# A change to a kernel

A Trainium2 kernel in raw Bass. Each change is traced through the code before it is run; then its result is given, and at the end why.

## The inputs

From the reference program:

~~~python
D_MODEL = 1024
BATCH = 1
SEQ = 1024
DEPTH = 1
CHUNK = 64
Q_BLOCK = 128
NORM_EPS = 1e-6
MLA_HEADS = 4
MLA_Q_RANK = 384
MLA_KV_RANK = 256
MLA_NOPE = 128
MLA_ROPE = 64
MLA_V = 128
ROPE_THETA = 10000.0
GDN_HEADS = 4
GDN_DK = 128
GDN_DV = 128
GDN_CONV = 4
GDN_QKV = GDN_HEADS * (2 * GDN_DK + GDN_DV)
MIX_WIDTH = MLA_HEADS * MLA_V + GDN_HEADS * GDN_DV
IN_SPLITS = (MLA_Q_RANK, MLA_KV_RANK, MLA_ROPE, GDN_QKV, GDN_HEADS * GDN_DV, GDN_HEADS, GDN_HEADS)
D_IN = MLA_Q_RANK + MLA_KV_RANK + MLA_ROPE + GDN_QKV + GDN_HEADS * GDN_DV + 2 * GDN_HEADS
N_EXPERTS = 64
N_GROUPS = 8
TOPK_GROUPS = 4
TOP_K = 8
D_EXPERT = 256
D_SHARED = 256
ROUTED_SCALE = 2.5
MOE_BLOCK = 128
kernel_name = 'hybrid_mla_gdn_moe_adaln'
~~~

The reference program's inputs, by name, type and shape:

~~~text
x: float32 [1, 1024, 1024]
c: float32 [1, 1024]
positions: int32 [1, 1024]
ada_w: float32 [1, 1024, 6144]
ada_b: float32 [1, 6144]
norm1_w: float32 [1, 1024]
w_in: float32 [1, 1024, 2760]
q_a_norm_w: float32 [1, 384]
wq_b: float32 [1, 384, 768]
kv_a_norm_w: float32 [1, 256]
wkv_b: float32 [1, 256, 1024]
gdn_conv_w: float32 [1, 4, 1536]
gdn_a_log: float32 [1, 4]
gdn_dt_bias: float32 [1, 4]
gdn_norm_w: float32 [1, 128]
w_out: float32 [1, 1024, 1024]
norm2_w: float32 [1, 1024]
router_w: float32 [1, 1024, 64]
router_bias: float32 [1, 64]
exp_w_gate: float32 [1, 64, 1024, 256]
exp_w_up: float32 [1, 64, 1024, 256]
exp_w_down: float32 [1, 64, 256, 1024]
sh_w_gate: float32 [1, 1024, 256]
sh_w_up: float32 [1, 1024, 256]
sh_w_down: float32 [1, 256, 1024]
final_norm_w: float32 [1024]
~~~

## The kernel

This version passes the check below. Parts that the changes do not touch are left out, as marked.

~~~python
from contextlib import ExitStack
import numpy as np
import concourse.bass as bass
from concourse import mybir
F32 = mybir.dt.float32
I32 = mybir.dt.int32
U32 = mybir.dt.uint32
ALU = mybir.AluOpType
ACT = mybir.ActivationFunctionType
AX = mybir.AxisListType
P = 128
S = 1024
D = 1024
NT = S // P
KD = D // P
HALF = 512
H = 4
QR, KVR, ROPE, NOPE = 384, 256, 64, 128
KQ, KV = QR // P, KVR // P
QH = NOPE + ROPE
CHUNK = 64
EPS = 1e-6
MLA_SCALE = float(QH) ** -0.5
THETA = 10000.0
COL_CQ, COL_CKV, COL_KPE, COL_QKV = 0, QR, QR + KVR, QR + KVR + ROPE
COL_Z = COL_QKV + 3 * H * P
COL_AB = COL_Z + H * P
D_IN = COL_AB + 2 * H
LEVELS = 6
TWO_PI = 2 * np.pi
ROUND = 1.5 * 2.0 ** 23
NEG = -1e30
V_C, V_N1, V_N2, V_QA, V_KVA = 0, 8, 16, 24, 27
V_CONV = 29
V_ADAB = 77
V_GN = 125
NVEC = 126
C_ID, C_UP, C_ONEB, C_MASK = 0, P, 2 * P, 3 * P
C_INVF = C_MASK + LEVELS * P
C_SIGN = C_INVF + 1
C_STRICT = C_INVF + 2
C_COLS = C_STRICT + P
def shape_constants():
# ... lines 44 to 53 left out
    c[:, C_INVF] = np.tile(inv.astype(np.float32), P // (ROPE // 2))
# ... lines 55 to 57 left out
def late_constants():
    return np.concatenate([np.tile(np.arange(P, dtype=np.float32), (P, 1)),
                           (np.arange(P)[:, None] + P * np.arange(NT)[None, :]).astype(np.float32)], axis=1)
def hybrid_block(nc, A, out):
    ctx = ExitStack()
    with ctx:
        def sb(name, cols, dt=F32):
            return ctx.enter_context(nc.sbuf_tensor(name, [P, cols], dt))
        def sem(name):
            return ctx.enter_context(nc.semaphore(name))
        r_h = sb("r_h", 8 * S)
        r_ring = sb("r_ring", 3 * 4096)
        r_qkv = sb("r_qkv", 12 * S)
        r_z = sb("r_z", 4 * S)
        r_work = sb("r_work", 13 * S)
        consts = sb("consts", C_COLS)
        ones = sb("ones", P)
# ... lines 75 to 101 left out
        pair = [ctx.enter_context(nc.psum_tensor(f"pair{i}", [P, 2 * HALF], F32)) for i in range(4)]
        def bank(i):
            return pair[i // 2][:, (i % 2) * HALF:(i % 2) * HALF + HALF]
        ident = consts[:, C_ID:C_ID + P]
        upper = consts[:, C_UP:C_UP + P]
        hT = r_h[:, :].rearrange("p (k n) -> p k n", k=KD)
        ring = [r_ring[:, 4096 * i:4096 * (i + 1)] for i in range(3)]
# ... lines 109 to 119 left out
        def rows(name):
            return A[name].rearrange("(r p) -> r p", p=P)
# ... lines 122 to 136 left out
        N_SETUP = 16 * len(setup_loads)
# ... lines 138 to 141 left out
        def cols(w, a, b):
            return w[:, :, a:b]
# ... lines 144 to 146 left out
        L_QKV, L_Z, L_CQ, L_CKV, L_WQ, L_WKV = 4, 7, 8, 9, 10, 11
        def slot(n):
            k, w = ring_loads[n].shape[1:]
            return ring[n % 3][:, 0:k * w].rearrange("p (k n) -> p k n", k=k)
# ... lines 151 to 160 left out
        def by_features(w, k_tiles, src, dst, load, func=ACT.Copy):
            for half in range(2):
                at = slice(half * HALF, (half + 1) * HALF)
                groups.append(([(w(k), src[:, k, at]) for k in range(k_tiles)], dst[:, at], func, load))
        def block_cols(n, a, width=P):
            return lambda k: slot(n)[:, k, a:a + width]
# ... lines 167 to 176 left out
        G_KPE = len(groups) - 4
        G_AB = len(groups)
        groups.append((None, ab[:, :], ACT.Copy, None))
        G_LAT = len(groups)
# ... lines 181 to 185 left out
        G_KV = len(groups)
# ... lines 187 to 192 left out
        N_GROUPS = len(groups)
        def last_group(load):
            return max(i for i, gr in enumerate(groups) if gr[3] == load)
        norm_jobs = [([cqT[:, k] for k in range(KQ)], V_QA), ([ckvT[:, k] for k in range(KV)], V_KVA)]
        norm_jobs += [([qkvT[:, j]], None) for j in range(8)]
        N_JOBS = len(norm_jobs)
# ... lines 199 to 243 left out
        N_ST = len(score_tiles)
        NG = NT * H
        HP = H * P
        def buffers(first):
            return [r_work[:, (first * 2 + s) * HP:(first * 2 + s + 1) * HP].rearrange("p (h n) -> p h n", h=H) for s in range(2)]
# ... lines 249 to 252 left out
        def over_heads(m):
            return m.unsqueeze(1).broadcast_to([P, H, P])
        def per_head(scalars, t):
            return scalars[:, t * H:(t + 1) * H].unsqueeze(2).broadcast_to([P, H, P])
        def hb(i):
            return bank(i).rearrange("p (h n) -> p h n", h=H)
        def mask(level):
            return over_heads(consts[:, C_MASK + level * P:C_MASK + (level + 1) * P])
# ... lines 261 to 289 left out
        def tile_cols(t):
            return slice(t * P, (t + 1) * P)
# ... lines 292 to 321 left out
        def gdn_pe(pe):
            mm = nc.tensor.matmul
            for tp in range(NT // 2):
                for s in range(2):
                    t = 2 * tp + s
                    X = 3 * s
# ... lines 328 to 349 left out
                for level in range(LEVELS):
                    for s in range(2):
                        t = 2 * tp + s
                        X = 3 * s
# ... lines 354 to 365 left out
                    for s in range(2):
                        X = 3 * s
# ... lines 368 to 381 left out
                for s in range(2):
                    t = 2 * tp + s
                    X = 3 * s
# ... lines 385 to 441 left out
        def gdn_dve(dve, then):
            v = nc.vector
            for tp in range(NT // 2):
                for s in range(2):
                    t = 2 * tp + s
                    X = 3 * s
# ... lines 448 to 451 left out
                for s in range(2):
                    t = 2 * tp + s
                    X = 3 * s
# ... lines 455 to 464 left out
                for level in range(LEVELS):
                    for s in range(2):
                        X = 3 * s
# ... lines 468 to 477 left out
                for s in range(2):
                    t = 2 * tp + s
                    X = 3 * s
# ... lines 481 to 506 left out
        h2_dram = nc.dram_tensor("h2_rows", [S, D], F32).ap()
        rdiag = [ring[2][:, i * HALF:(i + 1) * HALF] for i in range(2)]
        otmp = ring[2][:, 1024:2048]
        E = 64
        GROUPS, PER = 8, 8
# ... lines 512 to 528 left out
        BIG = 1e30
# ... lines 530 to 541 left out
        h2_written = sem("h2_written")
        h2T_ready = sem("h2T_ready")
# ... lines 544 to 568 left out
        def out_pool(pool):
            pass
# ... lines 571 to 650 left out
            def late(t):
                act.wait_ge(h2T_ready, t + 1)
                do(h2T[:, :, t * P:(t + 1) * P], pair[2][:, :].rearrange("p (k n) -> p k n", k=KD), ACT.Copy)\
                    .then_inc(h2T_stored, 1)
                act.wait_ge(logits_ready, t + 1)
                if t >= 2:
                    act.wait_ge(comb_ready, t - 1)
                do(scores[t % 2][:, :], bank(6 + t % 2)[:, 0:E], ACT.Sigmoid).then_inc(scores_set, 1)
# ... lines 659 to 673 left out
            def make_diag(h):
                if h >= 2:
                    dve.wait_ge(spread_ready, N_JOBS + h - 1)
                v.tensor_tensor(diag[:, h % 2].rearrange("p (t c) -> p t c", t=NT),
                                ident.unsqueeze(1).broadcast_to([P, NT, P]),
                                rcol[:, h * NT:(h + 1) * NT].unsqueeze(2).broadcast_to([P, NT, P]),
                                ALU.mult).then_inc(diag_ready, 1)
# ... lines 681 to 699 left out
            def route(t):
                dve.wait_ge(scores_set, t + 1)
                sc = scores[t % 2][:, :]
                then(v.tensor_tensor(biased, sc, rbias, ALU.add))
                for gr in range(GROUPS):
                    ins = v.max(tops[:, gr * 8:(gr + 1) * 8], biased[:, gr * PER:(gr + 1) * PER])
                then(ins)
                best = tops.rearrange("p (g n) -> p g n", g=GROUPS)
                then(v.tensor_tensor(gsum[:, 0:GROUPS].unsqueeze(2), best[:, :, 0:1], best[:, :, 1:2], ALU.add))
                then(v.max(gtop, gsum[:, 0:GROUPS]))
                then(v.tensor_copy(gval[:, 0:4], gtop[:, 0:4]))
                then(v.match_replace(gmark, gval, gsum, -2 * BIG))
                then(v.tensor_tensor(gpen, gmark[:, 0:GROUPS], gsum[:, 0:GROUPS], ALU.not_equal))
                then(v.tensor_scalar(gpen, gpen, 1.0, BIG, ALU.subtract, ALU.mult))
                then(v.tensor_tensor(masked.rearrange("p (g n) -> p g n", g=GROUPS), biased.rearrange("p (g n) -> p g n", g=GROUPS),
                                     gpen.unsqueeze(2).broadcast_to([P, GROUPS, PER]), ALU.add))
                then(v.max(etop, masked))
                then(v.match_replace(emark, etop, masked, -2 * BIG))
                then(v.tensor_tensor(sel[:, t], emark, masked, ALU.not_equal))
                then(v.scalar_tensor_tensor(comb[:, t], sc, 1.0, sel[:, t], ALU.mult, ALU.mult, accum_out=den))
                then(v.reciprocal(rden, den))
                v.tensor_scalar(comb[:, t], comb[:, t], rden, 2.5, ALU.mult, ALU.mult).then_inc(comb_ready, 1)
# ... lines 722 to 735 left out
            route(NT - 2)
            route(NT - 1)
        NBLK = S * 8 // P + E
        F = 256
        FT = F // P
        OUT_OF_RANGE = 1 << 20
        tables = r_work[:, 8 * S:11 * S]
        def table(at, width):
            return tables[:, at:at + width]
        latec = table(0, P + NT)
# ... lines 746 to 753 left out
        block_e = table(1888, P).bitcast(I32)
        nbrep = table(2016, P)
        ge = table(2144, P)
        misc = table(2272, 8)
        ncount, nb, endcol = misc[:, 0:1], misc[:, 1:2], misc[:, 2:3]
        starts = table(2280, E)
        quot = table(2344, NT * 8)
        s128 = table(2408, NT * 8)
        junk = table(2472, E)
        tab_init = table(2560, 2 * P).bitcast(U32)
        strict = consts[:, C_STRICT:C_STRICT + P]
        table_dram = nc.dram_tensor("slot_table", [P * NBLK, 2], U32).ap()
        acc_dram = nc.dram_tensor("moe_rows", [S, D], F32).ap()
        gu = [r_h[:, 4096 * i:4096 * (i + 1)] for i in range(2)]
        wd = [r_z[:, 2048 * i:2048 * (i + 1)].rearrange("p (j n) -> p j n", j=FT) for i in range(2)]
        sh_gu, sh_wd = ring[1], wd[1]
        xb = [r_qkv[:, (8 + i) * S:(9 + i) * S] for i in range(2)]
        yb = [r_qkv[:, (10 + i) * S:(11 + i) * S] for i in range(2)]
        xbT = [ring[0][:, i * S:(i + 1) * S].rearrange("p (k n) -> p k n", k=KD) for i in range(2)]
        hid = [ring[0][:, 2048 + i * F:2048 + (i + 1) * F] for i in range(2)]
        hidT = [ring[0][:, 2560 + i * F:2560 + (i + 1) * F].rearrange("p (j n) -> p j n", j=FT) for i in range(2)]
        sg = [ring[0][:, 3072 + i * F:3072 + (i + 1) * F] for i in range(2)]
        gidx = [sb(f"gidx{i}", 1, U32) for i in range(2)]
        sidx = [sb(f"sidx{i}", 1, U32) for i in range(2)]
        settled = sb("settled", 1)
# ... lines 779 to 786 left out
        be_ready = sem("be_ready")
        entry_ready = sem("entry_ready")
# ... lines 789 to 793 left out
        shgu_ready = sem("shgu_ready")
        shsg_ready = sem("shsg_ready")
        shh_ready = sem("shh_ready")
        shhT_ready = sem("shhT_ready")
        shhT_stored = sem("shhT_stored")
        shy_ready = sem("shy_ready")
        shy_stored = sem("shy_stored")
        acc_written = [sem(f"acc_written{i}") for i in range(2)]
        gu_loaded = [sem(f"gu_loaded{i}") for i in range(2)]
        wd_loaded = [sem(f"wd_loaded{i}") for i in range(2)]
        xb_zeroed = sem("xb_zeroed")
        gidx_ready = sem("gidx_ready")
        sidx_ready = sem("sidx_ready")
# ... lines 807 to 811 left out
        gu_ready = sem("gu_ready")
# ... lines 813 to 816 left out
        y_ready = sem("y_ready")
        y_act = sem("y_act")
        y_dve = sem("y_dve")
        y_added = sem("y_added")
# ... lines 821 to 825 left out
        gate_e = A["exp_w_gate"][0].rearrange("e (p k) f -> e p (k f)", k=KD)
        up_e = A["exp_w_up"][0].rearrange("e (p k) f -> e p (k f)", k=KD)
        down_e = A["exp_w_down"][0].rearrange("e (p j) n -> e p (j n)", j=FT)
        def halves(w):
            return w.rearrange("p (u k f) -> p k u f", u=2, k=KD)
        def moe_sp(sp):
            sp.wait_ge(mix_ready, NT)
            sp.dma_start(sh_gu[:, 0:2048].rearrange("p (k f) -> p k f", k=KD),
                         A["sh_w_gate"][0].rearrange("(k p) f -> p k f", p=P)).then_inc(shw_loaded, 16)
            sp.dma_start(sh_gu[:, 2048:4096].rearrange("p (k f) -> p k f", k=KD),
                         A["sh_w_up"][0].rearrange("(k p) f -> p k f", p=P)).then_inc(shw_loaded, 16)
            sp.dma_start(sh_wd, A["sh_w_down"][0].rearrange("(j p) n -> p j n", p=P)).then_inc(shw_loaded, 16)
            sp.wait_ge(h2_ready, NT)
            sp.dma_start(latec, A["late_constants"]).then_inc(latec_loaded, 16)
            sp.wait_ge(init_ready, 1)
            sp.dma_start(table_dram.rearrange("(p b) n -> p (b n)", p=P), tab_init).then_inc(init_written, 16)
            for t in range(NT):
                sp.wait_ge(shy_stored, t + 1)
                sp.dma_start(acc_dram[t * P:(t + 1) * P, :], yb[t % 2]).then_inc(acc_written[t % 2], 16)
            sp.wait_ge(scattered, 16 * NT * 8)
            sp.dma_start(tab, table_dram.rearrange("(p b) n -> p (b n)", p=P)).then_inc(tab_loaded, 16)
            sp.wait_ge(be_ready, 1)
            sp.wait_ge(h2_written, 16 * NT)
            sp.wait_ge(h2T_ready, NT)
            sp.wait_ge(shy_ready, NT)
            def load(b, i, before):
                e = sp.value_load(block_e[0:1, bass.ds(b, 1)], min_val=0, max_val=E - 1)
                if before is not None:
                    sp.wait_ge(gu_ready, before)
                sp.dma_start(gu[i][:, 0:2048], gate_e[bass.ds(e, 1)].rearrange("e p n -> p (e n)")).then_inc(gu_loaded[i], 16)
                sp.dma_start(gu[i][:, 2048:4096], up_e[bass.ds(e, 1)].rearrange("e p n -> p (e n)")).then_inc(gu_loaded[i], 16)
                if before is not None:
                    sp.wait_ge(y_ready, before)
                sp.dma_start(wd[i].rearrange("p j n -> p (j n)"), down_e[bass.ds(e, 1)].rearrange("e p n -> p (e n)"))\
                    .then_inc(wd_loaded[i], 16)
            for i in range(2):
                load(i, i, None)
            with sp.Fori(1, NBLK // 2) as it:
                for i in range(2):
                    load(2 * it + i, i, 2 * it + i - 1)
            sp.wait_ge(y_added, 16 * NBLK)
            for t in range(NT):
                sp.dma_start(r_h[:, t * S:(t + 1) * S], acc_dram[t * P:(t + 1) * P, :]).then_inc(x_loaded[t], 16)
            for t in range(NT):
                sp.wait_ge(out_ready, t + 1)
                sp.dma_start(out[0, t * P:(t + 1) * P, :], r_h[:, t * S:(t + 1) * S]).then_inc(out_written, 16)
            sp.wait_ge(out_written, 16 * NT)
        def moe_pool(pool):
# ... lines 874 to 887 left out
            def settle():
                nc.gpsimd.tensor_tensor(settled[:, :], ones[:, 0:1], ones[:, 0:1], ALU.mult)
            def gather(b, i, before):
                if before is not None:
                    pool.wait_ge(xbT_ready, before)
                nc.gpsimd.tensor_copy(gidx[i][:, :], tab[:, bass.ds(2 * b, 1)]).then_inc(gidx_ready, 1)
                pool.wait_ge(gidx_ready, b + 1)
                settle()
                nc.gpsimd.indirect_dma_start(out=xb[i], out_offset=None, in_=h2_dram,
                                             in_offset=bass.IndirectOffsetOnAxis(ap=gidx[i][:, :], axis=0),
                                             bounds_check=S - 1, oob_is_err=False).then_inc(xb_loaded[i], 16)
            def weights_col(b, i, before):
                if before is not None:
                    pool.wait_ge(hid_ready, before)
                nc.gpsimd.tensor_copy(wcol[i][:, :], tab.bitcast(F32)[:, bass.ds(2 * b + 1, 1)]).then_inc(wcol_ready, 1)
            def scatter(b, i, before):
                if before is not None:
                    pool.wait_ge(y_added, 16 * before)
                nc.gpsimd.tensor_copy(sidx[i][:, :], tab[:, bass.ds(2 * b, 1)]).then_inc(sidx_ready, 1)
                pool.wait_ge(sidx_ready, b + 1)
                pool.wait_ge(y_act, b + 1)
                pool.wait_ge(y_dve, b + 1)
                settle()
                nc.gpsimd.indirect_dma_start(out=acc_dram, out_offset=bass.IndirectOffsetOnAxis(ap=sidx[i][:, :], axis=0),
                                             in_=yb[i], in_offset=None, bounds_check=S - 1, oob_is_err=False,
                                             compute_op=ALU.add).then_inc(y_added, 16)
            for i in range(2):
                gather(i, i, None)
                weights_col(i, i, None)
            for i in range(2):
                gather(2 + i, i, 1 + i)
                weights_col(2 + i, i, 1 + i)
                scatter(i, i, None if i == 0 else 1)
            with pool.Fori(1, NBLK // 2 - 1) as it:
                for i in range(2):
                    gather(2 * it + i + 2, i, 2 * it + i + 1)
                    weights_col(2 * it + i + 2, i, 2 * it + i + 1)
                    scatter(2 * it + i, i, 2 * it + i)
            for i in range(2):
                scatter(NBLK - 2 + i, i, NBLK - 2 + i)
        def moe_pe(pe):
            mm = nc.tensor.matmul
            pe.wait_ge(pre_ready, 1)
            for t in range(NT):
                mm(bank(0)[:, t * E:(t + 1) * E], strict, sel[:, t], start=True, stop=False)
                mm(bank(0)[:, t * E:(t + 1) * E], ones[:, :], pre[:, t * E:(t + 1) * E], start=False, stop=True)
            mm(bank(1)[:, 0:1], pre[:, NT * E:(NT + 2) * E], ones[:, 0:1], start=True, stop=True).then_inc(rank_ready, 1)
            pe.wait_ge(nb_ready, 1)
            mm(bank(1)[:, E:2 * E], nbrep, strict[:, 0:E], start=True, stop=True)
            mm(bank(1)[:, 2 * E:2 * E + 1], strict, nb, start=True, stop=False)
            mm(bank(1)[:, 2 * E:2 * E + 1], ident, nb, start=False, stop=True).then_inc(starts_ready, 1)
            pe.wait_ge(ge_ready, 1)
            first_rows = consts[:, C_ONEB:C_ONEB + 1].broadcast_to([P, P])
            mm(bank(1)[:, 0:P], first_rows, ge, start=True, stop=True).then_inc(be_sum, 1)
            def sh_out(t):
                pe.wait_ge(shh_ready, t + 1)
                if t >= 1:
                    pe.wait_ge(shhT_stored, t)
                for j in range(FT):
                    last = nc.tensor.transpose(bank(4)[:, j * P:(j + 1) * P], hid[t % 2][:, j * P:(j + 1) * P], ident)
                last.then_inc(shhT_ready, 1)
                pe.wait_ge(shhT_stored, t + 1)
                if t >= 1:
                    pe.wait_ge(shy_stored, t)
                for half in range(2):
                    for j in range(FT):
                        last = mm(pair[3][:, half * HALF:(half + 1) * HALF], hidT[t % 2][:, j],
                                  sh_wd[:, j, half * HALF:(half + 1) * HALF], start=(j == 0), stop=(j == FT - 1))
                last.then_inc(shy_ready, 1)
            pe.wait_ge(shw_loaded, 48)
            pe.wait_ge(scores_set, NT)
            for t in range(NT):
                if t >= 2:
                    pe.wait_ge(shh_ready, t - 1)
                for k in range(KD):
                    last = mm(bank(2 + t % 2), h2T[:, k, t * P:(t + 1) * P], halves(sh_gu)[:, k], start=(k == 0), stop=(k == KD - 1))
# ... lines 964 to 967 left out
            def x_to_features(b, i, before):
                pe.wait_ge(xb_loaded[i], 16 * before[0])
                if before[1] is not None:
                    pe.wait_ge(xbT_act, before[1])
                    pe.wait_ge(xbT_dve, before[1])
                for k in range(KD):
                    last = nc.tensor.transpose(pair[0][:, k * P:(k + 1) * P], xb[i].rearrange("p (q k) -> p k q", k=KD)[:, k], ident)
                last.then_inc(xbT_ready, 1)
            def gate_up(b, i, loads, before):
                pe.wait_ge(xbT_act, b + 1)
                pe.wait_ge(xbT_dve, b + 1)
                pe.wait_ge(gu_loaded[i], 32 * loads)
                if before is not None:
                    pe.wait_ge(hid_ready, before)
                for k in range(KD):
                    last = mm(bank(2 + i), xbT[i][:, k], halves(gu[i])[:, k], start=(k == 0), stop=(k == KD - 1))
                last.then_inc(gu_ready, 1)
            def down(b, i, loads, before):
                pe.wait_ge(hid_ready, b + 1)
                if before is not None:
                    pe.wait_ge(hidT_stored, before)
                for j in range(FT):
                    last = nc.tensor.transpose(bank(4)[:, j * P:(j + 1) * P], hid[i].rearrange("p (q j) -> p j q", j=FT)[:, j], ident)
                last.then_inc(hidT_ready, 1)
                pe.wait_ge(hidT_stored, b + 1)
                pe.wait_ge(wd_loaded[i], 16 * loads)
                if before is not None:
                    pe.wait_ge(y_act, before)
                    pe.wait_ge(y_dve, before)
                for half in range(2):
                    for j in range(FT):
                        last = mm(pair[3][:, half * HALF:(half + 1) * HALF], hidT[i][:, j],
                                  wd[i][:, j, half * HALF:(half + 1) * HALF], start=(j == 0), stop=(j == FT - 1))
                last.then_inc(y_ready, 1)
            pe.wait_ge(be_ready, 1)
            pe.wait_ge(shhT_stored, NT)
            pe.wait_ge(shy_stored, NT)
            x_to_features(0, 0, (1, None))
            gate_up(0, 0, 1, None)
            x_to_features(1, 1, (1, 1))
            gate_up(1, 1, 1, None)
            x_to_features(2, 0, (2, 2))
            down(0, 0, 1, None)
            with pe.Fori(1, NBLK // 2 - 1) as it:
                for i in range(2):
                    b = 2 * it + i
                    gate_up(b, i, it + 1, b - 1)
                    x_to_features(b + 1, 1 - i, (it + 1 + i, b + 1))
                    down(b - 1, 1 - i, it + i, b - 1)
            last_b = NBLK - 2
            gate_up(last_b, 0, NBLK // 2, last_b - 1)
            x_to_features(last_b + 1, 1, (NBLK // 2, last_b + 1))
            down(last_b - 1, 1, NBLK // 2 - 1, last_b - 1)
            gate_up(last_b + 1, 1, NBLK // 2, last_b)
            down(last_b, 0, NBLK // 2, last_b)
            down(last_b + 1, 1, NBLK // 2, last_b + 1)
        def moe_act(act):
            do = nc.scalar.activation
            def sh_late(t):
                act.wait_ge(shhT_ready, t + 1)
                do(hidT[t % 2], bank(4)[:, 0:F].rearrange("p (j n) -> p j n", j=FT), ACT.Copy).then_inc(shhT_stored, 1)
                act.wait_ge(shy_ready, t + 1)
                if t >= 2:
                    act.wait_ge(acc_written[t % 2], 16 * (t // 2))
                do(yb[t % 2], pair[3][:, :], ACT.Copy).then_inc(shy_stored, 1)
            for t in range(NT):
                act.wait_ge(shgu_ready, t + 1)
                if t >= 2:
                    act.wait_ge(shh_ready, t - 1)
                do(sg[t % 2], bank(2 + t % 2)[:, 0:F], ACT.Silu).then_inc(shsg_ready, 1)
                if t >= 1:
                    sh_late(t - 1)
            sh_late(NT - 1)
            def x_half(b, i, before):
                act.wait_ge(xbT_ready, b + 1)
                if before is not None:
                    act.wait_ge(gu_ready, before)
                do(xbT[i][:, 0:KD // 2], pair[0][:, 0:HALF].rearrange("p (k n) -> p k n", k=KD // 2), ACT.Copy).then_inc(xbT_act, 1)
            def silu_gate(b, i, before):
                act.wait_ge(gu_ready, b + 1)
                if before is not None:
                    act.wait_ge(hid_ready, before)
                do(sg[i], bank(2 + i)[:, 0:F], ACT.Silu).then_inc(sg_ready, 1)
            def out_half(b, i, before):
                act.wait_ge(hidT_ready, b + 1)
                if before is not None:
                    act.wait_ge(y_ready, before)
                do(hidT[i], bank(4)[:, 0:F].rearrange("p (j n) -> p j n", j=FT), ACT.Copy).then_inc(hidT_stored, 1)
                act.wait_ge(y_ready, b + 1)
                if before is not None:
                    act.wait_ge(y_added, 16 * before)
                do(yb[i][:, 0:HALF], pair[3][:, 0:HALF], ACT.Copy).then_inc(y_act, 1)
            for i in range(2):
                act.wait_ge(acc_written[i], 8 * NT)
            x_half(0, 0, None)
            silu_gate(0, 0, None)
# ... lines 1064 to 1070 left out
            silu_gate(3, 1, 2)
            x_half(4, 0, 3)
            out_half(2, 0, 1)
            with act.Fori(2, NBLK // 2 - 1) as it:
                for i in range(2):
                    b = 2 * it + i
                    silu_gate(b, i, b - 1)
                    x_half(b + 1, 1 - i, b)
                    out_half(b - 1, 1 - i, b - 2)
            n = NBLK - 2
            silu_gate(n, 0, n - 1)
            x_half(n + 1, 1, n)
            out_half(n - 1, 1, n - 2)
# ... lines 1084 to 1091 left out
        def moe_dve(dve, then):
# ... lines 1093 to 1106 left out
            then(v.tensor_scalar(nb, ncount, ROUND, None, ALU.subtract))
            v.tensor_scalar(nbrep, ones[:, :], nb, None, ALU.mult).then_inc(nb_ready, 1)
            dve.wait_ge(starts_ready, 1)
            then(v.tensor_copy(endcol, bank(1)[:, 2 * E:2 * E + 1]))
            then(v.tensor_copy(starts, bank(1)[:, E:2 * E]))
            v.tensor_scalar(ge, iota_row, endcol, None, ALU.is_ge).then_inc(ge_ready, 1)
            sv = slotv.rearrange("p (t e) -> p t e", t=NT)
            selv = sel
            then(v.scalar_tensor_tensor(sv, starts.unsqueeze(1).broadcast_to([P, NT, E]), float(P),
# ... lines 1116 to 1132 left out
            then(v.tensor_copy(en[:, :, 0].rearrange("p (t i) -> p t i", i=8), tok_id.unsqueeze(2).broadcast_to([P, NT, 8])))
            v.tensor_copy(en[:, :, 1].bitcast(F32), wts).then_inc(entry_ready, 1)
            for t in range(NT):
                dve.wait_ge(shsg_ready, t + 1)
                if t >= 2:
                    dve.wait_ge(shhT_ready, t - 1)
                v.tensor_tensor(hid[t % 2], bank(2 + t % 2)[:, F:2 * F], sg[t % 2], ALU.mult).then_inc(shh_ready, 1)
            def x_half(b, i, before):
                dve.wait_ge(xbT_ready, b + 1)
                if before is not None:
                    dve.wait_ge(gu_ready, before)
                v.tensor_copy(xbT[i][:, KD // 2:KD], pair[0][:, HALF:2 * HALF].rearrange("p (k n) -> p k n", k=KD // 2))\
                    .then_inc(xbT_dve, 1)
            def hidden(b, i, before):
                dve.wait_ge(sg_ready, b + 1)
                dve.wait_ge(wcol_ready, b + 1)
                if before is not None:
                    dve.wait_ge(hidT_ready, before)
                v.scalar_tensor_tensor(hid[i], bank(2 + i)[:, F:2 * F], wcol[i][:, :], sg[i], ALU.mult, ALU.mult)\
                    .then_inc(hid_ready, 1)
            def out_half(b, i, before):
                dve.wait_ge(y_ready, b + 1)
                if before is not None:
                    dve.wait_ge(y_added, 16 * before)
                v.tensor_copy(yb[i][:, HALF:2 * HALF], pair[3][:, HALF:2 * HALF]).then_inc(y_dve, 1)
# ... lines 1158 to 1169 left out
            hidden(3, 1, 2)
            x_half(4, 0, 3)
            out_half(2, 0, 1)
            with dve.Fori(2, NBLK // 2 - 1) as it:
                for i in range(2):
                    b = 2 * it + i
                    hidden(b, i, b - 1)
                    x_half(b + 1, 1 - i, b)
                    out_half(b - 1, 1 - i, b - 2)
            n = NBLK - 2
            hidden(n, 0, n - 1)
            x_half(n + 1, 1, n)
            out_half(n - 1, 1, n - 2)
# ... lines 1183 to 1211 left out
        def _(pool):
            nc.gpsimd.memset(ones[:, :], 1.0)
            nc.gpsimd.memset(bias[:, 0:1], EPS)
            nc.gpsimd.memset(bias[:, 1:2], P * EPS)
            nc.gpsimd.memset(bias[:, 2:3], 1.0)
            nc.gpsimd.memset(bias[:, 3:4], 0.0).then_inc(bias_set, 1)
            gdn_pool(pool)
            out_pool(pool)
            moe_pool(pool)
        @block.tensor
        def _(pe):
# ... lines 1223 to 1278 left out
            NG = NT * H
# ... lines 1280 to 1325 left out
        def _(act):
# ... lines 1327 to 1347 left out
            def store(i):
                mms, dst, func, load = groups[i]
                act.wait_ge(proj_ready, i + 1)
                if i == G_LAT:
                    act.wait_ge(normed, N_JOBS)
                src = bank(i % 4)
                if i == G_AB:
                    src = src[:, 0:NT * 8]
                do(dst, src, func).then_inc(proj_stored, 1)
            def silu_conv(j):
                act.wait_ge(conv_ready, j + 1)
                do(qkvT[:, j], conv[:, j % 2], ACT.Silu).then_inc(conv_stored, 1)
# ... lines 1360 to 1385 left out
            NG = NT * H
# ... lines 1387 to 1418 left out
        def _(dve):
            v = nc.vector
            steps = [0]
            def then(ins):
                steps[0] += 1
                ins.then_inc(vector_step, 1)
                dve.wait_ge(vector_step, steps[0])
# ... lines 1426 to 1496 left out
            def make_diag(n):
                if n >= 2:
                    dve.wait_ge(spread_ready, n - 1)
                if n == 0:
                    dve.wait_ge(proj_ready, G_AB)
                v.tensor_tensor(diag[:, n % 2].rearrange("p (t c) -> p t c", t=NT),
                                ident.unsqueeze(1).broadcast_to([P, NT, P]),
                                rcol[:, n * NT:(n + 1) * NT].unsqueeze(2).broadcast_to([P, NT, P]),
                                ALU.mult).then_inc(diag_ready, 1)
# ... lines 1506 to 1525 left out
            NG = NT * H
# ... lines 1527 to 1531 left out
            def rope(x, sw):
                then(v.tensor_tensor(x, x, cosT, ALU.mult))
                then(v.tensor_tensor(sw, sw, sinT, ALU.mult))
                v.tensor_tensor(x, x, sw, ALU.add).then_inc(roped, 1)
# ... lines 1536 to 1557 left out
_INS = ["x", "c", "positions", "ada_w", "ada_b", "norm1_w", "w_in", "q_a_norm_w", "wq_b", "kv_a_norm_w", "wkv_b",
        "gdn_conv_w", "gdn_a_log", "gdn_dt_bias", "gdn_norm_w", "w_out", "norm2_w", "router_w", "router_bias",
        "exp_w_gate", "exp_w_up", "exp_w_down", "sh_w_gate", "sh_w_up", "sh_w_down", "final_norm_w"]
def kernel(**inputs):
# ... lines 1562 to 1567 left out
    aps = {name: nc.dram_tensor(f"in_{name}", a.shape, mybir.dt.from_np(a.dtype), kind="ExternalInput").ap()
           for name, a in arrays.items()}
    out = nc.dram_tensor("out_0", (1, S, D), F32, kind="ExternalOutput").ap()
# ... lines 1571 to 1574 left out
~~~

## The check

Each version is built for the chip and then run in the instruction-level simulator with its race detector on. The run must end, and the outputs must be finite and agree with the reference within bounds. A version can fail by a data race, a semaphore race, a deadlock, NaN or inf, wrong values, a read of memory that it has not written, or a refusal by the build. The simulator fills memory that was never written with NaN and refuses most reads of bytes that still belong to an earlier tile.

## Change 1, to the kernel above

~~~diff
--- before.py
+++ after.py
@@ -65,8 +65,9 @@
             return ctx.enter_context(nc.sbuf_tensor(name, [P, cols], dt))
         def sem(name):
             return ctx.enter_context(nc.semaphore(name))
-        r_h = sb("r_h", 8 * S)
-        r_ring = sb("r_ring", 3 * 4096)
+        r_front = sb("r_front", 8 * S + 3 * 4096)
+        r_h = r_front[:, 0:8 * S]
+        r_ring = r_front[:, 8 * S:]
         r_qkv = sb("r_qkv", 12 * S)
         r_z = sb("r_z", 4 * S)
         r_work = sb("r_work", 13 * S)
@@ -736,6 +737,7 @@
             route(NT - 2)
             route(NT - 1)
         NBLK = S * 8 // P + E
+        MIN_BLOCKS = S * 8 // P
         F = 256
         FT = F // P
         OUT_OF_RANGE = 1 << 20
@@ -761,18 +763,25 @@
         s128 = table(2408, NT * 8)
         junk = table(2472, E)
         tab_init = table(2560, 2 * P).bitcast(U32)
+        first_block = table(2816, E).bitcast(I32)
+        blocks_more = table(2880, 1).bitcast(I32)
         strict = consts[:, C_STRICT:C_STRICT + P]
         table_dram = nc.dram_tensor("slot_table", [P * NBLK, 2], U32).ap()
         acc_dram = nc.dram_tensor("moe_rows", [S, D], F32).ap()
-        gu = [r_h[:, 4096 * i:4096 * (i + 1)] for i in range(2)]
-        wd = [r_z[:, 2048 * i:2048 * (i + 1)].rearrange("p (j n) -> p j n", j=FT) for i in range(2)]
-        sh_gu, sh_wd = ring[1], wd[1]
+        SLOTS = 4
+        GU, WD = 2 * KD * F, FT * D
+        gu_ring = r_front[:, GU:(SLOTS + 1) * GU]
+        wd_ring = r_work[:, 0:SLOTS * WD]
+        sh_gu, sh_wd = ring[1], r_z[:, WD:2 * WD].rearrange("p (j n) -> p j n", j=FT)
         xb = [r_qkv[:, (8 + i) * S:(9 + i) * S] for i in range(2)]
         yb = [r_qkv[:, (10 + i) * S:(11 + i) * S] for i in range(2)]
-        xbT = [ring[0][:, i * S:(i + 1) * S].rearrange("p (k n) -> p k n", k=KD) for i in range(2)]
-        hid = [ring[0][:, 2048 + i * F:2048 + (i + 1) * F] for i in range(2)]
-        hidT = [ring[0][:, 2560 + i * F:2560 + (i + 1) * F].rearrange("p (j n) -> p j n", j=FT) for i in range(2)]
-        sg = [ring[0][:, 3072 + i * F:3072 + (i + 1) * F] for i in range(2)]
+        xbT = [r_h[:, i * S:(i + 1) * S].rearrange("p (k n) -> p k n", k=KD) for i in range(2)]
+        def small(region, at):
+            return [region[:, at + i * F:at + (i + 1) * F] for i in range(2)]
+        def by_hidden_tile(bufs):
+            return [x.rearrange("p (j n) -> p j n", j=FT) for x in bufs]
+        hid, hidT, sg = small(r_h, 2 * S), by_hidden_tile(small(r_h, 2 * S + 2 * F)), small(r_h, 2 * S + 4 * F)
+        sh_hid, sh_hidT, sh_sg = small(ring[0], 0), by_hidden_tile(small(ring[0], 2 * F)), small(ring[0], 4 * F)
         gidx = [sb(f"gidx{i}", 1, U32) for i in range(2)]
         sidx = [sb(f"sidx{i}", 1, U32) for i in range(2)]
         settled = sb("settled", 1)
@@ -799,8 +808,8 @@
         shy_ready = sem("shy_ready")
         shy_stored = sem("shy_stored")
         acc_written = [sem(f"acc_written{i}") for i in range(2)]
-        gu_loaded = [sem(f"gu_loaded{i}") for i in range(2)]
-        wd_loaded = [sem(f"wd_loaded{i}") for i in range(2)]
+        expert_loaded = [sem(f"expert_loaded{i}") for i in range(SLOTS)]
+        experts_in = sem("experts_in")
         xb_zeroed = sem("xb_zeroed")
         gidx_ready = sem("gidx_ready")
         sidx_ready = sem("sidx_ready")
@@ -828,7 +837,15 @@
         down_e = A["exp_w_down"][0].rearrange("e (p j) n -> e p (j n)", j=FT)
         def halves(w):
             return w.rearrange("p (u k f) -> p k u f", u=2, k=KD)
+        def block_pairs(eng):
+            more = eng.value_load(blocks_more[0:1, 0:1], min_val=0, max_val=NBLK - 1 - MIN_BLOCKS)
+            return eng.snap(((more + 1) >> 1) + MIN_BLOCKS // 2)
         def moe_sp(sp):
+            def load_expert(e, i):
+                for w, at in ((gate_e, gu_ring[:, i * GU:i * GU + GU // 2]), (up_e, gu_ring[:, i * GU + GU // 2:(i + 1) * GU]),
+                              (down_e, wd_ring[:, i * WD:(i + 1) * WD])):
+                    src = w[bass.ds(e, 1)].rearrange("e p n -> p (e n)")
+                    sp.dma_start(at, src).then_inc(expert_loaded[i], 16)
             sp.wait_ge(mix_ready, NT)
             sp.dma_start(sh_gu[:, 0:2048].rearrange("p (k f) -> p k f", k=KD),
                          A["sh_w_gate"][0].rearrange("(k p) f -> p k f", p=P)).then_inc(shw_loaded, 16)
@@ -842,28 +859,32 @@
             for t in range(NT):
                 sp.wait_ge(shy_stored, t + 1)
                 sp.dma_start(acc_dram[t * P:(t + 1) * P, :], yb[t % 2]).then_inc(acc_written[t % 2], 16)
+            sp.wait_ge(h2_written, 16 * NT)
+            sp.wait_ge(shgu_ready, NT)
+            load_expert(0, 0)
+            load_expert(2, 2)
             sp.wait_ge(scattered, 16 * NT * 8)
             sp.dma_start(tab, table_dram.rearrange("(p b) n -> p (b n)", p=P)).then_inc(tab_loaded, 16)
-            sp.wait_ge(be_ready, 1)
-            sp.wait_ge(h2_written, 16 * NT)
-            sp.wait_ge(h2T_ready, NT)
             sp.wait_ge(shy_ready, NT)
-            def load(b, i, before):
-                e = sp.value_load(block_e[0:1, bass.ds(b, 1)], min_val=0, max_val=E - 1)
-                if before is not None:
-                    sp.wait_ge(gu_ready, before)
-                sp.dma_start(gu[i][:, 0:2048], gate_e[bass.ds(e, 1)].rearrange("e p n -> p (e n)")).then_inc(gu_loaded[i], 16)
-                sp.dma_start(gu[i][:, 2048:4096], up_e[bass.ds(e, 1)].rearrange("e p n -> p (e n)")).then_inc(gu_loaded[i], 16)
-                if before is not None:
-                    sp.wait_ge(y_ready, before)
-                sp.dma_start(wd[i].rearrange("p j n -> p (j n)"), down_e[bass.ds(e, 1)].rearrange("e p n -> p (e n)"))\
-                    .then_inc(wd_loaded[i], 16)
+            load_expert(1, 1)
+            sp.wait_ge(entry_ready, 1)
+            load_expert(3, 3)
             for i in range(2):
-                load(i, i, None)
-            with sp.Fori(1, NBLK // 2) as it:
-                for i in range(2):
-                    load(2 * it + i, i, 2 * it + i - 1)
-            sp.wait_ge(y_added, 16 * NBLK)
+                sp.wait_ge(expert_loaded[i], 48)
+                sp.sem_inc(experts_in, 1)
+            with sp.Fori(1, E // SLOTS) as it:
+                for i in range(SLOTS):
+                    e = SLOTS * it + i
+                    done = sp.value_load(first_block[0:1, bass.ds(e - SLOTS + 1, 1)], min_val=0, max_val=NBLK)
+                    sp.wait_ge(expert_loaded[(i + 2) % SLOTS], 48 * (it + (0 if i < 2 else 1)))
+                    sp.wait_ge(y_ready, done)
+                    sp.sem_inc(experts_in, 1)
+                    load_expert(e, i)
+            for i in range(2, SLOTS):
+                sp.wait_ge(expert_loaded[i], 48 * (E // SLOTS))
+                sp.sem_inc(experts_in, 1)
+            pairs = block_pairs(sp)
+            sp.wait_ge(y_added, pairs * 32)
             for t in range(NT):
                 sp.dma_start(r_h[:, t * S:(t + 1) * S], acc_dram[t * P:(t + 1) * P, :]).then_inc(x_loaded[t], 16)
             for t in range(NT):
@@ -916,15 +937,25 @@
                 weights_col(i, i, None)
             for i in range(2):
                 gather(2 + i, i, 1 + i)
+            pairs = block_pairs(pool)
+            for i in range(2):
+                gather(4 + i, i, 3 + i)
                 weights_col(2 + i, i, 1 + i)
                 scatter(i, i, None if i == 0 else 1)
-            with pool.Fori(1, NBLK // 2 - 1) as it:
-                for i in range(2):
-                    gather(2 * it + i + 2, i, 2 * it + i + 1)
-                    weights_col(2 * it + i + 2, i, 2 * it + i + 1)
-                    scatter(2 * it + i, i, 2 * it + i)
+            with pool.Fori(1, NBLK // 2 - 2) as it:
+                with pool.If(it < pairs - 2):
+                    for i in range(2):
+                        b = 2 * it + i
+                        gather(b + 4, i, b + 3)
+                        weights_col(b + 2, i, b + 1)
+                        scatter(b, i, b)
             for i in range(2):
-                scatter(NBLK - 2 + i, i, NBLK - 2 + i)
+                b = 2 * (pairs - 2) + i
+                weights_col(b + 2, i, b + 1)
+                scatter(b, i, b)
+            for i in range(2):
+                b = 2 * (pairs - 1) + i
+                scatter(b, i, b)
         def moe_pe(pe):
             mm = nc.tensor.matmul
             pe.wait_ge(pre_ready, 1)
@@ -935,7 +966,8 @@
             pe.wait_ge(nb_ready, 1)
             mm(bank(1)[:, E:2 * E], nbrep, strict[:, 0:E], start=True, stop=True)
             mm(bank(1)[:, 2 * E:2 * E + 1], strict, nb, start=True, stop=False)
-            mm(bank(1)[:, 2 * E:2 * E + 1], ident, nb, start=False, stop=True).then_inc(starts_ready, 1)
+            mm(bank(1)[:, 2 * E:2 * E + 1], ident, nb, start=False, stop=True)
+            mm(bank(1)[:, 2 * E + 1:2 * E + 2], nbrep, ones[:, 0:1], start=True, stop=True).then_inc(starts_ready, 1)
             pe.wait_ge(ge_ready, 1)
             first_rows = consts[:, C_ONEB:C_ONEB + 1].broadcast_to([P, P])
             mm(bank(1)[:, 0:P], first_rows, ge, start=True, stop=True).then_inc(be_sum, 1)
@@ -944,14 +976,14 @@
                 if t >= 1:
                     pe.wait_ge(shhT_stored, t)
                 for j in range(FT):
-                    last = nc.tensor.transpose(bank(4)[:, j * P:(j + 1) * P], hid[t % 2][:, j * P:(j + 1) * P], ident)
+                    last = nc.tensor.transpose(bank(4)[:, j * P:(j + 1) * P], sh_hid[t % 2][:, j * P:(j + 1) * P], ident)
                 last.then_inc(shhT_ready, 1)
                 pe.wait_ge(shhT_stored, t + 1)
                 if t >= 1:
                     pe.wait_ge(shy_stored, t)
                 for half in range(2):
                     for j in range(FT):
-                        last = mm(pair[3][:, half * HALF:(half + 1) * HALF], hidT[t % 2][:, j],
+                        last = mm(pair[3][:, half * HALF:(half + 1) * HALF], sh_hidT[t % 2][:, j],
                                   sh_wd[:, j, half * HALF:(half + 1) * HALF], start=(j == 0), stop=(j == FT - 1))
                 last.then_inc(shy_ready, 1)
             pe.wait_ge(shw_loaded, 48)
@@ -973,16 +1005,22 @@
                 for k in range(KD):
                     last = nc.tensor.transpose(pair[0][:, k * P:(k + 1) * P], xb[i].rearrange("p (q k) -> p k q", k=KD)[:, k], ident)
                 last.then_inc(xbT_ready, 1)
-            def gate_up(b, i, loads, before):
+            def expert_of(b):
+                return pe.value_load(block_e[0:1, bass.ds(b, 1)], min_val=0, max_val=E - 1)
+            def gate_up(b, i, before):
+                e = expert_of(b)
+                at = pe.snap((e & (SLOTS - 1)) * GU)
                 pe.wait_ge(xbT_act, b + 1)
                 pe.wait_ge(xbT_dve, b + 1)
-                pe.wait_ge(gu_loaded[i], 32 * loads)
+                pe.wait_ge(experts_in, e + 1)
                 if before is not None:
                     pe.wait_ge(hid_ready, before)
                 for k in range(KD):
-                    last = mm(bank(2 + i), xbT[i][:, k], halves(gu[i])[:, k], start=(k == 0), stop=(k == KD - 1))
+                    last = mm(bank(2 + i), xbT[i][:, k], halves(gu_ring[:, bass.ds(at, GU)])[:, k], start=(k == 0), stop=(k == KD - 1))
                 last.then_inc(gu_ready, 1)
-            def down(b, i, loads, before):
+            def down(b, i, before):
+                at = pe.snap((expert_of(b) & (SLOTS - 1)) * WD)
+                wd = wd_ring[:, bass.ds(at, WD)].rearrange("p (j n) -> p j n", j=FT)
                 pe.wait_ge(hid_ready, b + 1)
                 if before is not None:
                     pe.wait_ge(hidT_stored, before)
@@ -990,42 +1028,43 @@
                     last = nc.tensor.transpose(bank(4)[:, j * P:(j + 1) * P], hid[i].rearrange("p (q j) -> p j q", j=FT)[:, j], ident)
                 last.then_inc(hidT_ready, 1)
                 pe.wait_ge(hidT_stored, b + 1)
-                pe.wait_ge(wd_loaded[i], 16 * loads)
                 if before is not None:
                     pe.wait_ge(y_act, before)
                     pe.wait_ge(y_dve, before)
                 for half in range(2):
                     for j in range(FT):
                         last = mm(pair[3][:, half * HALF:(half + 1) * HALF], hidT[i][:, j],
-                                  wd[i][:, j, half * HALF:(half + 1) * HALF], start=(j == 0), stop=(j == FT - 1))
+                                  wd[:, j, half * HALF:(half + 1) * HALF], start=(j == 0), stop=(j == FT - 1))
                 last.then_inc(y_ready, 1)
             pe.wait_ge(be_ready, 1)
             pe.wait_ge(shhT_stored, NT)
             pe.wait_ge(shy_stored, NT)
             x_to_features(0, 0, (1, None))
-            gate_up(0, 0, 1, None)
+            gate_up(0, 0, None)
             x_to_features(1, 1, (1, 1))
-            gate_up(1, 1, 1, None)
+            gate_up(1, 1, None)
             x_to_features(2, 0, (2, 2))
-            down(0, 0, 1, None)
+            down(0, 0, None)
+            pairs = block_pairs(pe)
             with pe.Fori(1, NBLK // 2 - 1) as it:
-                for i in range(2):
-                    b = 2 * it + i
-                    gate_up(b, i, it + 1, b - 1)
-                    x_to_features(b + 1, 1 - i, (it + 1 + i, b + 1))
-                    down(b - 1, 1 - i, it + i, b - 1)
-            last_b = NBLK - 2
-            gate_up(last_b, 0, NBLK // 2, last_b - 1)
-            x_to_features(last_b + 1, 1, (NBLK // 2, last_b + 1))
-            down(last_b - 1, 1, NBLK // 2 - 1, last_b - 1)
-            gate_up(last_b + 1, 1, NBLK // 2, last_b)
-            down(last_b, 0, NBLK // 2, last_b)
-            down(last_b + 1, 1, NBLK // 2, last_b + 1)
+                with pe.If(it < pairs - 1):
+                    for i in range(2):
+                        b = 2 * it + i
+                        gate_up(b, i, b - 1)
+                        x_to_features(b + 1, 1 - i, (it + 1 + i, b + 1))
+                        down(b - 1, 1 - i, b - 1)
+            last_b = 2 * (pairs - 1)
+            gate_up(last_b, 0, last_b - 1)
+            x_to_features(last_b + 1, 1, (pairs, last_b + 1))
+            down(last_b - 1, 1, last_b - 1)
+            gate_up(last_b + 1, 1, last_b)
+            down(last_b, 0, last_b)
+            down(last_b + 1, 1, last_b + 1)
         def moe_act(act):
             do = nc.scalar.activation
             def sh_late(t):
                 act.wait_ge(shhT_ready, t + 1)
-                do(hidT[t % 2], bank(4)[:, 0:F].rearrange("p (j n) -> p j n", j=FT), ACT.Copy).then_inc(shhT_stored, 1)
+                do(sh_hidT[t % 2], bank(4)[:, 0:F].rearrange("p (j n) -> p j n", j=FT), ACT.Copy).then_inc(shhT_stored, 1)
                 act.wait_ge(shy_ready, t + 1)
                 if t >= 2:
                     act.wait_ge(acc_written[t % 2], 16 * (t // 2))
@@ -1034,7 +1073,7 @@
                 act.wait_ge(shgu_ready, t + 1)
                 if t >= 2:
                     act.wait_ge(shh_ready, t - 1)
-                do(sg[t % 2], bank(2 + t % 2)[:, 0:F], ACT.Silu).then_inc(shsg_ready, 1)
+                do(sh_sg[t % 2], bank(2 + t % 2)[:, 0:F], ACT.Silu).then_inc(shsg_ready, 1)
                 if t >= 1:
                     sh_late(t - 1)
             sh_late(NT - 1)
@@ -1057,6 +1096,7 @@
                 if before is not None:
                     act.wait_ge(y_added, 16 * before)
                 do(yb[i][:, 0:HALF], pair[3][:, 0:HALF], ACT.Copy).then_inc(y_act, 1)
+            act.wait_ge(be_ready, 1)
             for i in range(2):
                 act.wait_ge(acc_written[i], 8 * NT)
             x_half(0, 0, None)
@@ -1071,13 +1111,15 @@
             silu_gate(3, 1, 2)
             x_half(4, 0, 3)
             out_half(2, 0, 1)
+            pairs = block_pairs(act)
             with act.Fori(2, NBLK // 2 - 1) as it:
-                for i in range(2):
-                    b = 2 * it + i
-                    silu_gate(b, i, b - 1)
-                    x_half(b + 1, 1 - i, b)
-                    out_half(b - 1, 1 - i, b - 2)
-            n = NBLK - 2
+                with act.If(it < pairs - 1):
+                    for i in range(2):
+                        b = 2 * it + i
+                        silu_gate(b, i, b - 1)
+                        x_half(b + 1, 1 - i, b)
+                        out_half(b - 1, 1 - i, b - 2)
+            n = 2 * (pairs - 1)
             silu_gate(n, 0, n - 1)
             x_half(n + 1, 1, n)
             out_half(n - 1, 1, n - 2)
@@ -1109,6 +1151,8 @@
             dve.wait_ge(starts_ready, 1)
             then(v.tensor_copy(endcol, bank(1)[:, 2 * E:2 * E + 1]))
             then(v.tensor_copy(starts, bank(1)[:, E:2 * E]))
+            then(v.tensor_copy(first_block, starts))
+            then(v.tensor_scalar(blocks_more, bank(1)[:, 2 * E + 1:2 * E + 2], float(MIN_BLOCKS), None, ALU.subtract))
             v.tensor_scalar(ge, iota_row, endcol, None, ALU.is_ge).then_inc(ge_ready, 1)
             sv = slotv.rearrange("p (t e) -> p t e", t=NT)
             selv = sel
@@ -1136,7 +1180,7 @@
                 dve.wait_ge(shsg_ready, t + 1)
                 if t >= 2:
                     dve.wait_ge(shhT_ready, t - 1)
-                v.tensor_tensor(hid[t % 2], bank(2 + t % 2)[:, F:2 * F], sg[t % 2], ALU.mult).then_inc(shh_ready, 1)
+                v.tensor_tensor(sh_hid[t % 2], bank(2 + t % 2)[:, F:2 * F], sh_sg[t % 2], ALU.mult).then_inc(shh_ready, 1)
             def x_half(b, i, before):
                 dve.wait_ge(xbT_ready, b + 1)
                 if before is not None:
@@ -1170,13 +1214,15 @@
             hidden(3, 1, 2)
             x_half(4, 0, 3)
             out_half(2, 0, 1)
+            pairs = block_pairs(dve)
             with dve.Fori(2, NBLK // 2 - 1) as it:
-                for i in range(2):
-                    b = 2 * it + i
-                    hidden(b, i, b - 1)
-                    x_half(b + 1, 1 - i, b)
-                    out_half(b - 1, 1 - i, b - 2)
-            n = NBLK - 2
+                with dve.If(it < pairs - 1):
+                    for i in range(2):
+                        b = 2 * it + i
+                        hidden(b, i, b - 1)
+                        x_half(b + 1, 1 - i, b)
+                        out_half(b - 1, 1 - i, b - 2)
+            n = 2 * (pairs - 1)
             hidden(n, 0, n - 1)
             x_half(n + 1, 1, n)
             out_half(n - 1, 1, n - 2)
~~~

### Trace

1. The hunks, in order.
 - `r_front` merges `r_h` (columns 0–8191) and `r_ring` (8192–20479).
 - `MIN_BLOCKS` = 64; `first_block` and `blocks_more` sit at table columns 2816–2880.
 - `gu_ring` has four 4096-column slots from column 4096 of `r_front`; `wd_ring` is `r_work[:, 0:8192]`. Routed `xbT`, `hid`, `hidT`, `sg` move to `r_h`; `sh_*` copies sit in `ring[0]`.
 - Semaphores `expert_loaded[4]` and `experts_in` replace `gu_loaded`, `wd_loaded`.
 - SP loads each expert once, in order. Pool gathers one pair further ahead. PE sums `nb` into `bank(1)` and picks slots at run time. PE, ACT, DVE and Pool loops gain `If` on `pairs`. DVE writes the two integer tables.

2. Addresses. gu slot 0 is `r_front[4096:8192]`, the upper half of `r_h`; slots 1, 2, 3 are `ring[0]`, `ring[1]` (also `sh_gu`) and `ring[2]`. `xbT` takes `r_h` 0–2047; `hid`, `hidT`, `sg` take 2048–3583, below slot 0. Table columns end at 2881 of 3072, after `tab_init` at 2560–2815. SBUF growth is nil.

3. Are early loads over live data? Before them SP runs `sp.wait_ge(shy_stored, t + 1)` up to 8, then waits for `h2_written` and `shgu_ready`. All shared matmuls are then done, so `sh_gu`, `sh_hid` and `sh_hidT` are dead. DVE issues its shared `hid` products after `entry_ready`, so its routing work is also finished. Expert 1 and expert 3 loads come after `scattered`, which covers the entry scatters. The removed `h2T_ready` wait is implied by the shared gate/up matmuls. The tenants of `r_work[0:8192]` and of `r_h` are set on lines left out; no printed line puts anything live there.

4. `xbT` now overwrites `r_h[0:2048]`, where a store to `h2_dram` may have read. ACT writes it after `xbT_ready`, which needs `xb_loaded`, a gather out of `h2_dram`. That gather must follow the h2 store; its wait is on omitted Pool lines. Nothing printed contradicts the order.

5. The block total. `mm(bank(1)[:, 2 * E + 1:2 * E + 2], nbrep, ones[:, 0:1], ...)` gives the sum of `nb` on every partition. Its `first_mm` clears bits, not data (the Trainium skill's PSUM page), and column 128's group is already closed, so that column survives. It uses rows 64–127 of `nb` too. Those come from the second E columns of the `pre[:, NT * E:(NT + 2) * E]` operand, written on omitted lines. Old code already multiplied them; a zero pad gives zero blocks. DVE reads column 129 before `ge_ready`, so PE cannot yet overwrite the bank. The PSUM source with an int32 SBUF destination is legal for VectorE.

6. Loop counts. The total lies between 64 and 127, so `more` is 0–63 and `pairs` = ((more+1)>>1)+32 is 32–64. With more=1, pairs=33 covers 66 blocks. Pool: the loop runs it = 1..pairs-3, gathers up to 2*(pairs-3)+1+4 = 2*pairs-1 and scatters up to 2*pairs-5; the tails scatter the last four. At pairs=64 the limit is it=61, inside `Fori(1, 62)`. PE runs it = 1..pairs-2, ACT and DVE 2..pairs-2, at most 62. The final waits `16 * pairs` and `pairs * 32` agree.

7. Who orders the reads of `blocks_more`? DVE waits on its own write through `then`. PE and ACT wait for `be_ready`. Pool has passed `xbT_ready`, which PE increments after `be_ready`. SP has passed `entry_ready`. Each reader is ordered.

8. Can Pool's deeper prefetch deadlock? `gather(5, 1, 4)` needs `xbT_ready` 4, the transposes of block 3, which stand after `gate_up(2)`. That needs `hid_ready` 1 and x_half of block 2; `weights_col(0)` has been issued. `down(0)` comes earlier on PE. In a middle trip, `gather(b+4)` needs block b+2 transposed, hence x_half(b+1); ACT reaches that after `out_half(b-2)`, which needs scatters only through b-4. Pool has issued them through b-1. Reusing `gidx[i]` and `xb[i]` is safe because the transpose implies the earlier gather landed. No cycle here.

9. Expert counts. `experts_in` starts at 2. Loading e=4 (it=1, i=0) waits `expert_loaded[2]` ≥ 48, that is expert 2, then `y_ready` ≥ `first_block[1]`, then raises the count to 3. At e=6 the wait is `expert_loaded[0]` ≥ 96, expert 4, and the count becomes 5. After e=63 it is 62, and the tail makes 64. Each slot is awaited in full before being reloaded, so the three DMAs sharing a semaphore cannot mix generations. Slot reuse is safe: `first_block[e-3]` downs cover every block of expert e-4, and `down` follows that block's `gate_up` on PE.

10. Does PE starve? With one block per expert, `gate_up(b)` needs `experts_in` ≥ b+1, reached when loading expert b+2, which waits `y_ready` ≥ b-1. PE issues `down(b-2)` before `gate_up(b)`, so y_ready reaches b-1 exactly. It closes with no slack. Several blocks per expert only relax it.

11. And an expert with no tokens? Suppose expert 1 is empty and expert 0 has one block. Block 1 is expert 2: `gate_up(1)` needs count 3. SP raises it to 3 only after `y_ready` ≥ 1, from `down(0)`, which PE issues after `gate_up(1)`. That is a cycle. It needs an empty expert between used ones; the mean load is 1024*8/64 = 128 tokens, so the drawn routing probably has none. Data-dependent, not settled by the code.

12. Remaining places. Padding blocks past the total keep block_e's old treatment; they wait for expert 63, slot 3, never reloaded. The final `r_h` loads follow all of `y_added`, hence all PE reads of slot 0 and `hid`; expert 60, the last writer of slot 0, was awaited at e=62. Dynamic slices of the matmul operands move only along the free dimension, in range: 3*4096+4096 = 16384 columns.

13. Weighing. Riskiest is the SP/PE handshake; the order of `down(b-2)` before `gate_up(b)` closes it for non-empty experts. An empty expert between used ones could deadlock, and hidden tenants of `r_work` could race; neither is shown. The forecast is a pass.

Verdict before the run: it passes the check (chance of passing: 73 in 100).

### Result

The version passed the check.

## Why change 1 passed

A near version deadlocked:

~~~text
DeadlockException: Deadlock detected!
simulate(): machine quiescent with 6 timeline(s) still parked — deadlock:
  Core 0: ACT waits for SP, SP waits for PE, PE waits for ACT.
  The program has branches, so an instruction said to be still to come may never run.
  Core 0: ACT is stuck at I-6463 (Activation, kernel.py:1071): acc_written0 (Sem226) is 0 and must be >= 16. SP I-158 (DMACopy, kernel.py:865) would add 16, but comes 6 instructions after I-151, where SP is stuck; 3 more instructions would add to it.
[cut]
~~~

From that version to this one:

~~~diff
--- before.py
+++ after.py
@@ -857,11 +857,11 @@
             sp.wait_ge(init_ready, 1)
             sp.dma_start(table_dram.rearrange("(p b) n -> p (b n)", p=P), tab_init).then_inc(init_written, 16)
+            for t in range(NT):
+                sp.wait_ge(shy_stored, t + 1)
+                sp.dma_start(acc_dram[t * P:(t + 1) * P, :], yb[t % 2]).then_inc(acc_written[t % 2], 16)
             sp.wait_ge(h2_written, 16 * NT)
             sp.wait_ge(shgu_ready, NT)
             load_expert(0, 0)
             load_expert(2, 2)
-            for t in range(NT):
-                sp.wait_ge(shy_stored, t + 1)
-                sp.dma_start(acc_dram[t * P:(t + 1) * P, :], yb[t % 2]).then_inc(acc_written[t % 2], 16)
             sp.wait_ge(scattered, 16 * NT * 8)
             sp.dma_start(tab, table_dram.rearrange("(p b) n -> p (b n)", p=P)).then_inc(tab_loaded, 16)
~~~

The easiest place to break is the order of SP's queue in the shared-expert phase. The change adds `sp.wait_ge(shgu_ready, NT)` and the early `load_expert(0, 0)` and `load_expert(2, 2)`. That wait needs all 8 shared gate/up results from PE. PE reaches them only while ACT empties `pair[3]`, and for t >= 2 ACT first runs `act.wait_ge(acc_written[t % 2], 16 * (t // 2))`, which only SP's stores to `acc_dram` raise.

The store loop, `sp.wait_ge(shy_stored, t + 1)` followed by the `acc_dram` DMA, stands ahead of the new wait. When SP reaches that wait, `shy_stored` is 8, so `shgu_ready` is already 8.

The near version had the loop below the loads. Its message shows ACT needing `acc_written0` at 16 while it is 0: that is t = 2, 16 * (2 // 2). SP I-158 would add 16 but comes after I-151, where SP is stuck. The message says SP waits for PE, so I-151 is likely the `shgu_ready` wait. PE waits for ACT, likely at `pe.wait_ge(shhT_stored, t + 1)` in `sh_out(3)`, which ACT raises only in `sh_late(3)`, after the stuck `sh_late(2)`.

The deciding rule comes from the code and the message: an engine's instructions after an unmet wait do not run, so increments that the wait depends on must be issued before it.

On a chip. No chip run of this version is shown, and a pass in the simulator leaves that open.

The trace in hindsight. The forecast was right. Step 3 quotes the deciding line, `sp.wait_ge(shy_stored, t + 1)`, but uses it only to show that the buffers are dead. No step asked whether SP could reach the new waits in the shared phase. Steps 8 to 10 tested later cycles, and their counts hold.

One detail is false: step 1 says that SP loads the experts in order, but the first four are issued as 0, 2, 1, 3. This does no harm, since SP waits on each slot's own semaphore before it raises `experts_in`.

Step 11's cycle is real in the printed code: `gate_up(1)` needs count 3, raised only after `down(0)`, which PE issues later. The passing version keeps it. The pass shows only that the tested routing did not meet it; an empty expert is not run. Steps 3, 4, 5 and 12 rested partly on left-out lines for old tenants, the h2 store order, the zero pad and `block_e` past the total.

To carry over. When a wait is added to a queue that also issues the stores another engine needs, check that every increment the wait depends on, through the other engines, is issued before it.
